# A change to a kernel

A Trainium2 kernel in Tile. Each change is traced through the code before it is run; then its result is given, and at the end why.

## The inputs

From the reference program:

~~~python
D_MODEL = 1024
BATCH = 1
SEQ = 512
DEPTH = 4
N_MIXERS = 3
CHUNK = 64
LN_EPS = 1e-5
RMS_EPS = 1e-6
L2_EPS = 1e-6
DN_ALPHA = (2 * DEPTH) ** 0.25
DN_BETA = (8 * DEPTH) ** -0.25
D_FF = ((8 * D_MODEL + 3 * 256 - 1) // (3 * 256)) * 256
GDN_DK = 128
GDN_DV = 128
GDN_HEADS = D_MODEL // GDN_DK
GDN_KEY = GDN_HEADS * GDN_DK
GDN_VAL = GDN_HEADS * GDN_DV
GDN_CONV = 4
GDN_QKV = 2 * GDN_KEY + GDN_VAL
GDN_IN = GDN_QKV + GDN_VAL + 2 * GDN_HEADS
HGRN_DK = 128
HGRN_HEADS = D_MODEL // HGRN_DK
HGRN_DV = D_MODEL // HGRN_HEADS
HGRN_IN = 4 * D_MODEL
GLA_HEADS = 4
GLA_KEY = D_MODEL // 2
GLA_DK = GLA_KEY // GLA_HEADS
GLA_VAL = D_MODEL
GLA_DV = GLA_VAL // GLA_HEADS
GLA_RANK = 16
GLA_TAU = 16.0
GLA_IN = 2 * GLA_KEY + 2 * GLA_VAL + GLA_RANK
N_GDN = (DEPTH + 2) // 3
N_HGRN = (DEPTH + 1) // 3
N_GLA = DEPTH // 3
kernel_name = "hybrid_gdn_hgrn2_gla_deepnorm"
F32 = jnp.float32
~~~

The reference program's inputs, by name, type and shape:

~~~text
x: float32 [1, 512, 1024]
gdn_w_in: float32 [2, 1024, 4112]
gdn_conv_w: float32 [2, 4, 3072]
gdn_a_log: float32 [2, 8]
gdn_dt_bias: float32 [2, 8]
gdn_norm_w: float32 [2, 128]
gdn_w_out: float32 [2, 1024, 1024]
hgrn_w_in: float32 [1, 1024, 4096]
hgrn_lb_logits: float32 [4, 1024]
hgrn_norm_w: float32 [1, 128]
hgrn_w_out: float32 [1, 1024, 1024]
gla_w_in: float32 [1, 1024, 3088]
gla_w_gk2: float32 [1, 16, 512]
gla_b_gk: float32 [1, 512]
gla_norm_w: float32 [1, 256]
gla_w_out: float32 [1, 1024, 1024]
mix_ln_g: float32 [4, 1024]
mix_ln_b: float32 [4, 1024]
ffn_w_in: float32 [4, 1024, 5632]
ffn_w_down: float32 [4, 2816, 1024]
ffn_ln_g: float32 [4, 1024]
ffn_ln_b: float32 [4, 1024]
~~~

## The kernel

This version passes the check below. Parts that the changes do not touch are left out, as marked.

~~~python
from contextlib import ExitStack
from itertools import chain, repeat
import concourse.bass as bass
import concourse.tile as tile
from concourse import mybir
from concourse._compat import with_exitstack
F32 = mybir.dt.float32
F32R = mybir.dt.float32r
I32 = mybir.dt.int32
U8 = mybir.dt.uint8
AF = mybir.ActivationFunctionType
ALU = mybir.AluOpType
AX = mybir.AxisListType
PSUM = bass.MemoryType.PSUM
P = 128
T = 512
D = 1024
NT = T // P
KD = D // P
DEPTH = 4
DFF = 2816
NF = DFF // P
ALPHA = (2 * DEPTH) ** 0.25
LN_EPS = 1e-5
RMS_EPS = 1e-6
L2_EPS = 1e-6
H = 8
DK = 128
SCALE = DK ** -0.5
GLA_H = 4
GLA_TAU = 16.0
RSQRT_MAGIC = float(0x5F3759DF)
class Net:
    def __init__(self, ctx, tc, a, out):
        self.tc, self.nc, self.a, self.out = tc, tc.nc, a, out
        pool = lambda name, bufs, **kw: ctx.enter_context(tc.tile_pool(name=name, bufs=bufs, **kw))
        self.cp = pool("const", 1)
        self.raw = pool("raw", 2)
        self.wsp = pool("wsplit", 4)
        self.xp = pool("xT", 1)
        self.ar = pool("arena", 1)
        self.rawx = pool("rawx", 2)
        self.col = pool("cols", 2)
        self.mid = pool("mid", 1)
        self.dr = pool("dram", 2, space=bass.MemoryType.DRAM)
        self.acc = pool("acc", 4, space=PSUM)
        self.mx = pool("mx", 4, space=PSUM)
        self.n = 0
        self.deferred, self.late, self.lmask = [], [], None
        self.lo_eng = self.nc.vector
        self.xT = tuple(self.xp.tile([P, KD, T], F32R, name=n) for n in ("xTh", "xTl"))
        self.consts()
    def nm(self, s):
        self.n += 1
        return f"{s}_{self.n}"
    NRES = 8
    BUFS = {"st": 22, "sv": 5, "tr": 3, "on": 2, "vz": 6, "yy": 4}
    def t2(self, tag, shape=(P, 512), dt=F32, s="t"):
        return self.ar.tile(list(shape), dt, tag=tag, name=self.nm(s), bufs=self.BUFS[tag])
    def big(self, dt=F32):
        return self.ar.tile([P, 4, 512], dt, tag="nt", name=self.nm("nt"), bufs=2)
    def small(self, shape, dt=F32, tag=None, s="c", bufs=None):
        kw = {"bufs": bufs} if bufs else {}
        return self.col.tile(list(shape), dt, tag=tag or s, name=self.nm(s), **kw)
    def bank(self, pool, shape, s="ps"):
        return pool.tile(list(shape), F32, tag="b", name=self.nm(s))
    def consts(self):
        nc, cp = self.nc, self.cp
        V, G = nc.vector, nc.gpsimd
        c = lambda shape, dt, name: cp.tile(shape, dt, tag=name, name=name)
        self.ident = c([P, P], F32, "ident")
        G.memset(self.ident, 0.0)
        G.affine_select(out=self.ident, in_=self.ident, pattern=[[-1, P]], compare_op=ALU.not_equal,
                        fill=1.0, base=0, channel_multiplier=1)
        self.sel = c([40, H], F32R, "sel")
        V.tensor_tensor(self.sel, self.ident[:40, 0:H], self.ident[:40, 32:32 + H], ALU.add)
        self.ones = c([P, P], F32, "ones")
        G.memset(self.ones, 1.0)
        self.incl = c([P, P], F32, "incl")
        G.affine_select(out=self.incl, in_=self.ones, pattern=[[1, P]], compare_op=ALU.is_ge,
                        fill=0.0, base=0, channel_multiplier=-1)
        self.strict = c([P, P], F32, "strict")
        V.tensor_tensor(self.strict, self.incl, self.ident, ALU.subtract)
        pi = self.t2("sv", (P, 1), I32, s="pi")
        G.iota(pi, pattern=[[0, 1]], base=0, channel_multiplier=1)
        pm = c([P, 1], I32, "pm")
        V.tensor_scalar(pm, pi, 31, None, ALU.bitwise_and)
# ... lines 88 to 93 left out
        G.affine_select(out=self.eye16, in_=self.eye16, pattern=[[1, 16], [-1, 16]],
                        compare_op=ALU.not_equal, fill=1.0, base=0, channel_multiplier=0)
    def level_masks(self):
        V, G = self.nc.vector, self.nc.gpsimd
        xi, pi = (self.t2("sv", (P, P), I32, s="xp") for _ in range(2))
        G.iota(xi, pattern=[[1, P]], base=0, channel_multiplier=0)
        G.iota(pi, pattern=[[0, P]], base=0, channel_multiplier=1)
        V.tensor_tensor(xi, xi, pi, ALU.bitwise_xor)
        xf, tmp = (self.t2("sv", (P, P), s="mt") for _ in range(2))
        V.tensor_copy(xf, xi)
        self.lmask = {}
        for b in (1, 2, 4, 8):
            m = self.cp.tile([P, P // 2], U8, tag=f"lm{b}", name=f"lm{b}")
            V.tensor_scalar(tmp, xf, float(b), None, ALU.is_ge)
            V.tensor_tensor(tmp, tmp, self.strict, ALU.mult)
            odd = lambda t: t.rearrange("p (n e b) -> p n e b", e=2, b=b)[:, :, 1, :]
            V.scalar_tensor_tensor(m.rearrange("p (n b) -> p n b", b=b), odd(xf), float(2 * b), odd(tmp),
                                   ALU.is_lt, ALU.mult)
            self.lmask[b] = m
    def rsqrt(self, dst, x, n, key):
        V = self.nc.vector
        w = self.small([P, 3, n], F32, tag=f"rsq{key}", s="rsq")
        a, b, y = w[:, 0], w[:, 1], w[:, 2]
        V.tensor_scalar(y.bitcast(I32), x.bitcast(I32), -0.5, RSQRT_MAGIC, ALU.mult, ALU.add)
        for it in range(3):
            V.tensor_tensor(a, y, y, ALU.mult)
            V.scalar_tensor_tensor(b, a, -0.5, x, ALU.mult, ALU.mult)
            V.scalar_tensor_tensor(dst if it == 2 else y, b, 1.5, y, ALU.add, ALU.mult)
    def split_w(self, raw, shape, eng=None):
        nc = self.nc
        hi = self.wsp.tile(shape, F32R, tag="hi", name=self.nm("whi"))
        nc.scalar.copy(hi, raw)
        lo = self.wsp.tile(shape, F32R, tag="lo", name=self.nm("wlo"))
        (eng or nc.vector).tensor_tensor(lo, raw, hi.bitcast(F32), ALU.subtract)
        return hi, lo
    def load(self, view, shape):
        raw = self.raw.tile(shape, F32, tag="raw", name=self.nm("wraw"))
        self.nc.sync.dma_start(raw, view)
        return raw
    def funits(self, w, c0, n=2, eng=None):
        raw = self.load(w[:, c0:c0 + n * P].rearrange("(k p) c -> p k c", p=P), [P, KD, n * P])
        for j in range(n):
            yield self.split_w(raw[:, :, j * P:(j + 1) * P], [P, KD, P], eng)
    def narrow(self, view):
        nc = self.nc
        raw = self.mid.tile([P, KD, 16], F32, tag="rawb", name=self.nm("rawb"))
        nc.sync.dma_start(raw, view.rearrange("(k p) c -> p k c", p=P))
        wt = self.t2("sv", (P, KD, 48), F32R, s="wn")
        nc.gpsimd.memset(wt.bitcast(F32), 0.0)
        nc.vector.tensor_copy(wt[:, :, 0:16], raw)
        nc.vector.tensor_tensor(wt[:, :, 32:48], raw, wt[:, :, 0:16].bitcast(F32), ALU.subtract)
        return wt, None
    def proj2(self, w, c0):
        for wt in self.funits(w, c0):
            yield self.proj(wt)
    def mm3(self, out, a, b, start, stop):
        mm = self.nc.tensor.matmul
        (ah, al), (bh, bl) = a, b
        mm(out, ah, bl, start=start, stop=False)
        mm(out, ah, bh, start=False, stop=False)
        mm(out, al, bh, start=False, stop=stop)
    def proj(self, wt, m=P):
        ps = self.bank(self.acc, [P, T], "pj")
        self.proj_cols(ps, wt, slice(0, T), m)
        return ps
    def proj_cols(self, ps, wt, s, m=P):
        (wh, wl), (xh, xl) = wt, self.xT
        if wl is None:
            for k in range(KD):
                for x in (xl, xh):
                    self.nc.tensor.matmul(ps[:m, s], wh[:, k], x[:, k, s], start=k == 0 and x is xl,
                                          stop=k == KD - 1 and x is xh)
            return
        for k in range(KD):
            self.mm3(ps[:m, s], (wh[:, k], wl[:, k]), (xh[:, k, s], xl[:, k, s]), k == 0, k == KD - 1)
    def begin(self, wts):
        yield
        pss = [self.bank(self.acc, [P, T], "pj") for _ in wts]
        for i, (ps, (wt, m)) in enumerate(zip(pss, wts)):
            self.proj_cols(ps, wt, slice(0, 256), m)
            if i < 3:
                yield
        for ps, (wt, m) in zip(pss, wts):
            self.proj_cols(ps, wt, slice(256, 512), m)
        return pss
    def put_xT(self, i, src, e, gb=None):
        nc = self.nc
        xh, xl = self.xT
        ps = self.bank(self.mx, [P, 4, P], "xtp")
        for k in range(4):
            nc.tensor.transpose(ps[:, k], src[:, k * P:(k + 1) * P], self.ident)
        dst = (slice(None), slice(4 * e, 4 * e + 4), slice(i * P, (i + 1) * P))
# ... lines 186 to 197 left out
    def get_x(self):
        x = []
        for i in range(NT):
            x.append([self.t2("st", s="x") for _ in range(2)])
            for e in range(2):
                self.nc.sync.dma_start(x[i][e], self.x_dram[i * P:(i + 1) * P, e * 512:(e + 1) * 512])
        return x
    def early(self, unit):
        while self.late:
            self.late.pop(0)()
        return unit()
    def load_x(self):
        self.x_dram = self.a["x"][0]
        x = []
        def load(i):
            x.append([self.t2("st", s="x") for _ in range(2)])
            for e in range(2):
                self.nc.sync.dma_start(x[i][e], self.x_dram[i * P:(i + 1) * P, e * 512:(e + 1) * 512])
        def tr(i):
            for e in range(2):
                self.put_xT(i, x[i][e], e)
        load(0), load(1)
        with self.tc.manual_schedule(engines={mybir.EngineType.PE, mybir.EngineType.Activation}):
# ... lines 221 to 229 left out
            next(self.nxt)
    def split_w1(self, raw, dst):
        nc = self.nc
        hi, lo = dst
        nc.scalar.copy(hi, raw)
        nc.vector.tensor_tensor(lo, raw, hi.bitcast(F32), ALU.subtract)
        return hi, lo
# ... lines 237 to 254 left out
    def mm_tok(self, ps, i, kt, wt, start, stop):
        s = slice(i * P, (i + 1) * P)
        self.mm3(ps, (kt[0][:, s], kt[1][:, s]), wt, start, stop)
    def vblock(self, w, c0, dst):
        ps = [self.bank(self.acc, [P, 512], "vp") for _ in range(NT)]
        xh, xl = self.xT
        for k, wt in self.kblocks(w[:, c0:c0 + 512], 0, 0, KD):
            for i in range(NT):
                self.mm_tok(ps[i], i, (xh[:, k], xl[:, k]), wt, k == 0, k == KD - 1)
            if k == KD - 1:
                for i in range(NT):
                    self.nc.scalar.copy(dst[:, i], ps[i])
            if k % 2:
                yield
    def down_part(self, kt, w, k0, dh, pool, alpha):
        ps = [self.bank(pool, [P, 512], "dn") for _ in range(NT)]
        k1 = k0 + len(kt)
        for k, wt in self.kblocks(w, dh, k0, k1):
            for i in range(NT):
                self.mm_tok(ps[i], i, kt[k - k0], wt, k == k0, k == k1 - 1)
        for i in range(NT):
            self.add_x(ps[i], i, dh, alpha)
    def add_x(self, ps, i, dh, alpha):
        s = self.x[i][dh]
        self.nc.vector.scalar_tensor_tensor(s, s, alpha, ps, ALU.mult, ALU.add)
        return s
    def down_norm(self, kt, w, k0, pools, alpha, g, b, to_dram, to_out, rtags):
        nc, V = self.nc, self.nc.vector
        n = len(kt)
        lnw = []
        for v in (g, b):
            for e in range(2):
                t = self.t2("vz", s="lnw")
                nc.gpsimd.dma_start(t, v[e * 512:(e + 1) * 512].partition_broadcast(P))
                lnw.append(t)
        if not to_out:
            gb = self.columns(self.rows([v.rearrange("(k p) -> k p", p=P) for v in (g, b)]), "lngb")
        stats = self.small([P, NT, 2, 6], s="bnst")
        self.down_part(kt, w, k0, 0, pools[0], alpha)
        for i in range(NT):
            V.bn_stats(stats[:, i, 0], self.x[i][0])
        ps = [self.bank(pools[1], [P, 512], "dn") for _ in range(NT)]
        kr = n - self.NRES
        for k, wt in self.kblocks(w, 1, k0, k0 + kr):
            for i in range(NT):
                self.mm_tok(ps[i], i, kt[k - k0], wt, k == k0, False)
        res = list(self.kblocks(w, 1, k0 + kr, k0 + n, rtags))
        next(self.nxt)
        if to_dram:
            self.x_dram = self.dr.tile([T, D], F32, tag="xd", name=self.nm("xd"))
        def norm(i):
            V.bn_stats(stats[:, i, 1], self.add_x(ps[i], i, 1, alpha))
            c = self.small([P, 5], s="lnc", bufs=4)
            V.bn_aggr(c[:, 0:2], stats[:, i])
            V.tensor_scalar(c[:, 2:3], c[:, 1:2], LN_EPS, None, ALU.add)
            self.rsqrt(c[:, 3:4], c[:, 2:3], 1, "ln")
            V.scalar_tensor_tensor(c[:, 4:5], c[:, 0:1], -1.0, c[:, 3:4], ALU.mult, ALU.mult)
            for e in range(2):
                r = self.x[i][e]
                if i == NT - 1 and e == 0:
                    V.tensor_scalar(r, r, c[:, 0:1], c[:, 3:4], ALU.subtract, ALU.mult)
                else:
                    nc.scalar.activation(r, r, AF.Identity, bias=c[:, 4:5], scale=c[:, 3:4])
        def affine(i):
            last = to_out and i == NT - 1
            for e in range(2):
                r = self.x[i][e]
                if last:
                    for c, eng in (((slice(0, 512), V),) if e == 0 else ((slice(0, 256), V), (slice(256, 512), nc.gpsimd))):
                        eng.tensor_tensor(r[:, c], r[:, c], lnw[e][:, c], ALU.mult)
                        eng.tensor_tensor(r[:, c], r[:, c], lnw[2 + e][:, c], ALU.add)
                else:
                    (V if to_out and i < 2 else nc.gpsimd).tensor_tensor(r, r, lnw[e], ALU.mult)
                    nc.gpsimd.tensor_tensor(r, r, lnw[2 + e], ALU.add)
                if to_out or to_dram:
                    dst = self.out[0] if to_out else self.x_dram
                    nc.sync.dma_start(dst[i * P:(i + 1) * P, e * 512:(e + 1) * 512], r)
        def down(i, k1, k2):
            for k, wt in res[k1:k2]:
                self.mm_tok(ps[i], i, kt[k - k0], wt, k == k0, k == k0 + n - 1)
        def tr(i):
            for e in range(2):
                self.put_xT(i, self.x[i][e], e, gb)
        with self.tc.manual_schedule(engines={mybir.EngineType.PE}):
            for i in range(NT):
                cut = 0 if to_out or i < 2 else i - 1
                down(i, 0, cut)
                if cut:
                    tr(i - 2)
                down(i, cut, None)
                norm(i)
            if not to_out:
                next(self.nxt)
                tr(2)
                next(self.nxt)
                tr(3)
                next(self.nxt)
        for i in range(NT):
            affine(i)
    def ffn(self, layer, last):
        nc, a = self.nc, self.a
        w_in, w_dn = a["ffn_w_in"][layer], a["ffn_w_down"][layer]
        kt = []
        gu, uu = (self.funits(w_in, c0, eng=self.lo_eng) for c0 in (0, DFF))
        pss = yield from self.begin([(next(gu), P), (next(gu), P), (next(uu), P)])
        pss.append(self.proj(next(uu)))
        def up(f0, f1, pss=None):
            for f in range(f0, f1, 2):
                big = self.big(F32R) if f - f0 < 4 else None
                if pss is None or f > f0:
                    pss = [*self.proj2(w_in, f * P), *self.proj2(w_in, DFF + f * P)]
                for j in range(2):
                    s = self.t2("tr", s="sg")
                    nc.scalar.activation(s, pss[j], AF.Silu)
                    nc.vector.tensor_tensor(s, s, pss[2 + j], ALU.mult)
                    kt.append(self.split_t(s, "vz" if f + j == 11 else "st", big and (big[:, 2 * j], big[:, 2 * j + 1])))
        up(0, 12, pss)
        for dh in range(2):
            self.down_part(kt[:12], w_dn, 0, dh, self.mx, ALPHA)
        up(12, NF)
        self.down_norm(kt[12:], w_dn, 12, (self.mx, self.mx), 1.0, a["ffn_ln_g"][layer], a["ffn_ln_b"][layer],
                       not last, last, ("yy", "sv"))
    def out_proj(self, ys, w, layer):
        def parts():
            for h, y in enumerate(chain(ys, self.flush())):
                hi, lo = self.xT[0][:, h], self.xT[1][:, h]
                self.nc.scalar.copy(hi, y)
                self.nc.vector.tensor_tensor(lo, y, hi.bitcast(F32), ALU.subtract)
                yield hi, lo
        self.x = self.get_x()
        self.down_norm(Lazy(parts(), KD), w, 0, (self.acc, self.mx), ALPHA, self.a["mix_ln_g"][layer],
                       self.a["mix_ln_b"][layer], False, False, ("nt", "sv"))
    def split_t(self, s, tag, dst):
        hi, lo = dst or (self.t2(tag, dt=F32R, s="hhi"), self.t2(tag, dt=F32R, s="hlo"))
        self.nc.scalar.copy(hi, s)
        self.nc.vector.tensor_tensor(lo, s, hi.bitcast(F32), ALU.subtract)
        return hi, lo
    def rows(self, views):
        n = sum(v.shape[0] for v in views)
        st = self.mid.tile([n, P], F32, tag="stage", name=self.nm("stage"))
        r = 0
        for v in views:
            self.nc.gpsimd.dma_start(st[r:r + v.shape[0], :], v)
            r += v.shape[0]
        return st
    def columns(self, st, tag):
        n = st.shape[0]
        ps = self.bank(self.mx, [P, n], "stp")
        self.nc.tensor.transpose(ps, st, self.ident[:n, :n])
        t = self.mid.tile([P, n], F32, tag=tag, name=self.nm(tag))
        self.nc.vector.tensor_copy(t, ps)
        return t
    def tok(self, src, dst=None):
        ps = self.bank(self.mx, [P, NT, P], "tp")
        for i in range(NT):
            self.nc.tensor.transpose(ps[:, i], src[:, i * P:(i + 1) * P], self.ident)
        if dst is not None:
            self.nc.scalar.copy(dst, ps)
        return ps
    def head_stats(self, on, ss, i):
        junk = self.small([P, P], s="junk", bufs=2)
        self.nc.scalar.activation(junk, on, AF.Square, accum_out=ss[:, i:i + 1])
    def finish(self, heads, ss, dv, nw, tag, facs=None):
        nc, V, G = self.nc, self.nc.vector, self.nc.gpsimd
# ... lines 419 to 423 left out
        else:
            V.tensor_scalar(c[:, 0], ss, SCALE * SCALE / dv, RMS_EPS, ALU.mult, ALU.add)
        self.rsqrt(c[:, 1], c[:, 0], n * NT, "o")
        if facs is not None:
            V.scalar_tensor_tensor(c[:, 1], c[:, 1], SCALE, facs[0], ALU.mult, ALU.mult)
        else:
            V.tensor_scalar(c[:, 1], c[:, 1], SCALE, None, ALU.mult)
        todo = [(on, k, e) for k, (ons, gates) in enumerate(heads) for e, on in enumerate(ons)]
        for (on, k, e), eng in zip(todo, (V, G)):
            eng.tensor_tensor(on, on, c[:, 1, k * NT:(k + 1) * NT, None].broadcast_to([P, NT, P]), ALU.mult)
        self.deferred += [(on, nw[e], heads[k][1][e], tag) for on, k, e in todo]
    def flush(self):
        todo, self.deferred = self.deferred, []
        for on, nw, gate, tag in todo:
            pt = self.bank(self.mx, [P, T], "ytp")
            for i in range(NT):
                self.nc.tensor.transpose(pt[:, i * P:(i + 1) * P], on[:, i], self.ident)
            y = self.t2(tag, s="y")
            gate = gate[0][gate[1]]
            self.nc.vector.scalar_tensor_tensor(y, pt, nw, gate, ALU.mult, ALU.mult)
            yield y
    def gdn(self, layer, j):
        nc, a = self.nc, self.a
        V, S, G, mm = nc.vector, nc.scalar, nc.gpsimd, nc.tensor.matmul
        w = a["gdn_w_in"][j]
        wn = self.narrow(w[:, 4096:4112])
        cw = self.rows([a["gdn_conv_w"][j].rearrange("t (f p) -> (t f) p", p=P), a["gdn_norm_w"][j:j + 1, :]])
        par = self.mid.tile([P, 2, H], F32, tag="par", name=self.nm("par"))
        nc.gpsimd.dma_start(par[:, 0], a["gdn_a_log"][j].partition_broadcast(P))
        nc.gpsimd.dma_start(par[:, 1], a["gdn_dt_bias"][j].partition_broadcast(P))
        qu, ku = (self.funits(w, c0, eng=self.lo_eng) for c0 in (0, 1024))
        pb, *pre = yield from self.begin([(wn, 48), (next(qu), P), (next(qu), P), self.early(lambda: (next(ku), P))])
        pre = [pre[:2], (p for p in [pre[2], None])]
        with self.tc.high_priority():
            ba = self.t2("tr", s="ba")
            ba_copy = S.copy(ba[:48], pb[:48])
            pb = self.bank(self.mx, [P, NT, 48], "bat")
            for i in range(NT):
                nc.tensor.transpose(pb[:, i], ba[:48, i * P:(i + 1) * P], self.ident[:48, :48])
            pt = self.small([P, NT, 16], s="bat", bufs=1)
            V.tensor_copy(pt, pb[:, :, 32:48])
            V.tensor_tensor(pt, pt, pb[:, :, 0:16], ALU.add)
            cw = self.columns(cw, "cw")
            HC = H * NT
            names = ["beta", "y", "n", "e", "s", "s2", "p", "G", "Gl", "dl", "gam", "b2", "irk", "fac"]
            cols = self.mid.tile([P, len(names), HC], F32, tag="gcols", name=self.nm("gcols"))
            C = {nme: cols[:, k] for k, nme in enumerate(names)}
            C |= {"eG": C["s"], "neG": C["s2"], "fac2": C["p"]}
            hv = lambda t: t.rearrange("p (h c) -> p h c", c=NT)
            S.activation(hv(C["beta"]), pt[:, :, 0:8].rearrange("p c h -> p h c"), AF.Exp, scale=-1.0)
            V.tensor_scalar(C["beta"], C["beta"], 1.0, None, ALU.add)
            V.reciprocal(C["beta"], C["beta"])
            bc = lambda t: t[:, :, None].broadcast_to([P, H, NT])
            y, n, e, s, s2, p = (C[k] for k in ("y", "n", "e", "s", "s2", "p"))
            V.tensor_tensor(hv(y), pt[:, :, 8:16].rearrange("p c h -> p h c"), bc(par[:, 1]), ALU.add)
            V.scalar_tensor_tensor(n, y, -1.0, y, ALU.mult, ALU.min)
            S.activation(e, n, AF.Exp)
            with self.tc.issue_after(ba_copy.ins):
                S.activation(par[:, 0], par[:, 0], AF.Exp)
            V.tensor_scalar(s2, e, 2.0, None, ALU.add)
            V.reciprocal(s, s2)
            V.tensor_tensor(s, s, e, ALU.mult)
            V.tensor_tensor(s2, s, s, ALU.mult)
            V.tensor_scalar(p, s2, 1.0 / 15.0, None, ALU.mult)
            for k in (13, 11, 9, 7, 5, 3):
                V.scalar_tensor_tensor(p, p, 1.0 / k, s2, ALU.add, ALU.mult)
            V.scalar_tensor_tensor(p, p, 1.0, s, ALU.add, ALU.mult)
            V.tensor_scalar(n, y, 0.0, None, ALU.max)
            V.scalar_tensor_tensor(n, p, 2.0, n, ALU.mult, ALU.add)
            V.scalar_tensor_tensor(hv(e), hv(n), -1.0, bc(par[:, 0]), ALU.mult, ALU.mult)
            pg = self.bank(self.mx, [P, 2, HC], "pg")
            mm(pg[:, 0], self.incl, e, start=True, stop=True)
            mm(pg[:, 1], self.ones, e, start=True, stop=True)
            V.tensor_copy(cols[:, 7:9], pg)
            V.tensor_tensor(C["dl"], C["Gl"], C["G"], ALU.subtract)
            S.activation(C["dl"], C["dl"], AF.Exp)
            S.activation(C["gam"], C["Gl"], AF.Exp)
            S.activation(C["eG"], C["G"], AF.Exp)
            V.tensor_scalar(C["neG"], C["eG"], -1.0, None, ALU.mult)
            pr = self.bank(self.mx, [H, T], "prow")
            for i in range(NT):
                nc.tensor.transpose(pr[:, i * P:(i + 1) * P], hv(C["G"])[:, :, i], self.ident)
            gr = self.mid.tile([40, T], F32R, tag="grh", name=self.nm("gr"))
            G.memset(gr.bitcast(F32), 0.0)
            S.copy(gr[:H], pr)
            V.tensor_tensor(gr[32:32 + H], pr, gr[:H].bitcast(F32), ALU.subtract)
        def conv(ps, tile_no, dst):
            raw = self.rawx.tile([P, T + 3], F32, tag="rawx", name=self.nm("rawx"))
            G.memset(raw[:, 0:3], 0.0)
            S.copy(raw[:, 3:], ps)
            wc = lambda t: cw[:, t * 24 + tile_no:t * 24 + tile_no + 1]
            S.activation(dst, ps, AF.Copy, scale=wc(3))
            silus()
            for t in (2, 1, 0):
                V.scalar_tensor_tensor(dst, raw[:, t:t + T], wc(t), dst, ALU.mult, ALU.add)
            pending.append(dst)
        def silus():
            while pending:
                t = pending.pop()
                S.activation(t, t, AF.Silu)
        pending = []
        ys = []
        NB, NPAR = 4, 2
        def decays(b):
            nt4, dms = self.big().rearrange("p h (c t) -> p h c t", t=P), []
            for lh in range(NB):
                h = b * NB + lh
                gb = self.bank(self.mx, [P, T], "gb")
                mm(gb, self.sel[:, h:h + 1].broadcast_to([40, P]), gr, start=True, stop=True)
                dm = self.t2("st", (P, NT, P), s="dm")
                for i in range(NT):
                    V.tensor_scalar(dm[:, i], gb[:, i * P:(i + 1) * P], hv(C["G"])[:, h, i:i + 1], 0.0,
                                    ALU.subtract, ALU.min)
                S.activation(dm, dm, AF.Exp)
                G.tensor_tensor(nt4[:, lh], dm, self.strict[:, None, :].broadcast_to([P, NT, P]), ALU.mult)
                G.tensor_tensor(dm, dm, self.incl[:, None, :].broadcast_to([P, NT, P]), ALU.mult)
                dms.append(dm)
            return nt4, dms
        ahead = decays(0)
        for b in range(H // NB):
            nt4, dms = ahead
            ss = self.small([P, 2, NB * NT], s="ssqk")
            nb2 = self.small([P, NB * NT], s="nb2")
            st = {}
            for h0 in range(b * NB, b * NB + NB, 2):
                qs, ks = [], []
                for n, (lst, c0, t0) in enumerate(((qs, 0, 0), (ks, 1024, 8))):
                    for e, ps in enumerate(pre[n] if h0 == 0 else self.proj2(w, c0 + h0 * P)):
                        if ps is None:
                            ps = self.proj(next(ku))
                        lst.append(self.t2("st", s="qk"))
                        conv(ps, t0 + h0 + e, lst[-1])
                silus()
                if h0 == NB:
                    ys += self.flush()
                for h in (h0, h0 + 1):
                    q, k = qs[h - h0], ks[h - h0]
                    lh = h - b * NB
                    nt, dm = nt4[:, lh], dms[lh]
                    for src, dst in ((k, nt), (q, dm)):
                        pk = self.bank(self.mx, [P, NT, P], "kk")
                        for i in range(NT):
                            sl = slice(i * P, (i + 1) * P)
                            mm(pk[:, i], k[:, sl], src[:, sl], start=True, stop=True)
                        V.tensor_tensor(dst, pk, dst, ALU.mult)
                    kd = self.t2("st", (P, NT, P), s="kd")
                    for n_src, src in enumerate((k, q)):
                        ptk = self.tok(src)
                        if src is k:
                            V.tensor_tensor(kd, ptk, hv(C["dl"])[:, h, :, None].broadcast_to([P, NT, P]), ALU.mult)
                        for i in range(NT):
                            junk = self.small([P, P], s="junk", bufs=2)
                            S.activation(junk, ptk[:, i], AF.Square,
                                                 accum_out=ss[:, n_src, lh * NT + i:lh * NT + i + 1])
                    st[h] = (k, q, dm, kd)
                bs = slice(h0 * NT, (h0 + 2) * NT)
                ls = slice((h0 - b * NB) * NT, (h0 - b * NB + 2) * NT)
                se = self.small([P, 2, 2 * NT], s="sse")
                rs = self.small([P, 2, 2 * NT], s="rsk")
                V.tensor_scalar(se, ss[:, :, ls], L2_EPS, None, ALU.add)
                self.rsqrt(rs.rearrange("p a b -> p (a b)"), se.rearrange("p a b -> p (a b)"), 4 * NT, "qk")
                V.tensor_tensor(C["b2"][:, bs], rs[:, 0], rs[:, 0], ALU.mult)
                V.tensor_tensor(C["b2"][:, bs], C["b2"][:, bs], C["beta"][:, bs], ALU.mult)
                V.tensor_scalar(nb2[:, ls], C["b2"][:, bs], -1.0, None, ALU.mult)
                for e, eng in enumerate((G, V)):
                    lh = h0 - b * NB + e
                    eng.tensor_tensor(nt4[:, lh], nt4[:, lh],
                                      nb2[:, lh * NT:(lh + 1) * NT, None].broadcast_to([P, NT, P]), ALU.mult)
                V.tensor_copy(C["fac"][:, bs], rs[:, 1])
                V.tensor_tensor(C["fac2"][:, bs], rs[:, 1], rs[:, 1], ALU.mult)
                V.tensor_tensor(C["irk"][:, bs], se[:, 0], rs[:, 0], ALU.mult)
            vz = {}
            def values():
                for h0 in range(b * NB, b * NB + NB, 2):
                    for e, ps in enumerate(self.proj2(w, 2048 + h0 * P)):
                        vf = self.t2("tr", s="vf")
                        conv(ps, 16 + h0 + e, vf)
# ... lines 601 to 604 left out
                        G.tensor_tensor(vk, vk, C["irk"][:, hi, None].broadcast_to([P, NT, P]), ALU.mult)
# ... lines 606 to 618 left out
            def steps(h):
                k, q, am, kd = st[h]
                vk, zg = vz[h]
                U = nt4[:, h - b * NB]
# ... lines 623 to 644 left out
                            V.scalar_tensor_tensor(s_new, st_s, cc("gam", i), w3[:, 2], ALU.mult, ALU.add)
# ... lines 646 to 659 left out
            for g in range(b * NB, b * NB + NB, NPAR):
# ... lines 661 to 665 left out
                self.finish(fin, oss.rearrange("p h i -> p (h i)"), DK, [cw[:, 96:97]], "yy",
                            (C["fac"][:, hsl], C["fac2"][:, hsl]))
                if g == b * NB:
                    ys += self.flush()
        self.out_proj(ys, a["gdn_w_out"][j], layer)
    def solve(self, nt):
        nc = self.nc
        V, S, G, mm = nc.vector, nc.scalar, nc.gpsimd, nc.tensor.matmul
        hc = nt.shape[1]
        sv = lambda shape, s: self.t2("sv", shape, s=s)
        quads = [slice(32 * q, 32 * q + 32) for q in range(4)]
        half = [slice(32 * q, 32 * q + 16) for q in range(4)]
        u = self.small([P, 272], tag="u16", s="u16")
        U = u[:, :256].rearrange("p (i k) -> p i k", k=16)
        G.tensor_copy(U, self.eye16)
        xt = sv((P, 16, 2, 16), "xt")
        for r in quads:
            V.transpose(xt[r].rearrange("p c e s -> p c (e s)"),
                        nt[r, :, r].rearrange("p h (e c) -> p c e h", e=2))
        m = self.small([P, 272], tag="u16", s="m16")
        M = m[:, :256].rearrange("p (i k) -> p i k", k=16)
        V.tensor_scalar(M, xt[:, :, 0], self.hi16[:, 0:1], None, ALU.mult)
# ... lines 688 to 690 left out
        for c in range(1, 8):
            pr = self.small([P, 2, 7, 7], tag="prd", s="prd", bufs=2)
            V.tensor_tensor(pr[:, :, :c, :c], u8[:, :, :c, :c], m8[:, :, c:c + 1, :c].broadcast_to([P, 2, c, c]), ALU.mult)
            V.tensor_reduce(u8[:, :, :c, c], pr[:, :, :c, :c], AX.X, ALU.add)
        pr = sv((P, 8, 8, 8), "pr8")
        z = self.small([P, 8, 8], s="z8", bufs=1)
        V.tensor_tensor(pr, U[:, 0:8, None, 0:8].broadcast_to([P, 8, 8, 8]),
                        M[:, None, 8:16, 0:8].broadcast_to([P, 8, 8, 8]), ALU.mult)
        V.tensor_reduce(z, pr, AX.X, ALU.add)
        V.tensor_tensor(pr, z[:, :, None, :].broadcast_to([P, 8, 8, 8]),
                        U[:, 8:16, 8:16].rearrange("p c j -> p j c")[:, None].broadcast_to([P, 8, 8, 8]), ALU.mult)
        V.tensor_reduce(U[:, 0:8, 8:16], pr, AX.X, ALU.add)
        td, ud = sv((P, hc, 32), "td"), sv((P, hc, 32), "ud")
        for dst, src in ((td, U), (ud, U.rearrange("p s c -> p c s"))):
            V.transpose(dst.rearrange("p h (e c) -> p c e h", e=2), src[:, :, None, :].broadcast_to([P, 16, 2, 16]))
        yield 3
        py = self.bank(self.mx, [P, 2, hc, 16], "iy")
        V.memset(py, 0.0)
        pu = py[:, 1]
        for i in range(hc):
            for q, r in enumerate(half):
                mm(py[r, 0, i], nt[r, i, 32 * q + 16:32 * q + 32], td[r, i, 0:16], start=True, stop=True)
        yt = sv((P, hc, 16), "yt")
        S.copy(yt, py[:, 0])
        yield 1
        for i in range(hc):
            for r in half:
                mm(pu[r, i], yt[r, i], ud[r, i, 16:32], start=True, stop=True)
        V.scalar_tensor_tensor(ud[:, :, 16:32], ud[:, :, 16:32], self.hi16[:, 1:2], pu, ALU.mult, ALU.add)
        V.tensor_scalar(ud[:, :, 0:16], ud[:, :, 0:16], self.hi16[:, 0:1], None, ALU.mult)
        V.transpose(td, ud)
        yield 1
        y2 = sv((P, hc, 32), "y2")
        pu = self.bank(self.mx, [P, hc, 32], "iu")
        py = self.bank(self.mx, [P, hc, 32], "iy")
        for q in (0, 2):
            r1, r2 = quads[q], quads[q + 1]
            for i in range(hc):
                mm(py[r2, i], nt[r1, i, r2], td[r1, i], start=True, stop=True)
            S.copy(y2[r2], py[r2])
        for r in quads:
            G.tensor_copy(nt[r, :, r], ud[r])
        hh = hc // 2
        t64 = [sv((64, hh, 64), "t64") for _ in range(2)]
        for g in range(2):
            G.memset(t64[g][0:32, :, 32:64], 0.0)
            for r in quads[:2]:
                S.copy(t64[g][r, :, r], td[r, g * hh:(g + 1) * hh])
        yield 1
        for q in (0, 2):
            r1, r2 = quads[q], quads[q + 1]
            for i in range(hc):
                mm(pu[r1, i], y2[r2, i], ud[r2, i], start=True, stop=True)
            if q == 0:
                for g in range(2):
                    V.transpose(t64[g][32:64, :, 0:32], pu[r1, g * hh:(g + 1) * hh])
            V.tensor_copy(nt[r1, :, r2], pu[r1])
        yield 1
        lo, up = slice(0, 64), slice(64, P)
        for g in range(2):
            y3 = sv((P, hh, 64), "y3")
# ... lines 752 to 763 left out
        V, S, G, mm = nc.vector, nc.scalar, nc.gpsimd, nc.tensor.matmul
        am = self.t2("st", (P, NT, P), s="am")
        ps = self.bank(self.mx, [P, NT, P], "sd")
# ... lines 767 to 809 left out
    def decay_chains(self, heads):
        V, mm = self.nc.vector, self.nc.tensor.matmul
# ... lines 812 to 819 left out
        for i in range(NT):
            for e, (q, am, pt, kt, v) in enumerate(heads):
                mm(ob[e][:, i], am[:, i], v[:, i], start=True, stop=i == 0)
                if i > 0:
                    sn = self.small([P, P], s="Sst", bufs=5)
                    if i == 1:
                        V.tensor_copy(sn, su[e][:, 0])
                    else:
                        V.scalar_tensor_tensor(sn, st[e], pt[:, i - 1:i], su[e][:, i - 1], ALU.mult, ALU.add)
                    st[e] = sn
                    mm(ob[e][:, i], q[:, i * P:(i + 1) * P], sn, start=False, stop=True)
                self.nc.scalar.copy(ons[e][:, i], ob[e][:, i])
                self.head_stats(ons[e][:, i], ss[:, e], i)
        return ons, ss
    def hgrn(self, layer, j):
        nc, a = self.nc, self.a
        V, S = nc.vector, nc.scalar
# ... lines 837 to 840 left out
        c = self.mid.tile([P, 4, H], F32, tag="par", name=self.nm("lbc"))
        mxv, sm, lb, oml = (c[:, k] for k in range(4))
        V.tensor_tensor(mxv, lg[:, 0], lg[:, 1], ALU.max)
        for l in range(2, DEPTH):
            V.tensor_tensor(mxv, mxv, lg[:, l], ALU.max)
        V.tensor_tensor(lg, lg, mxv[:, None, :].broadcast_to([P, DEPTH, H]), ALU.subtract)
        S.activation(lg, lg, AF.Exp)
        V.tensor_tensor(sm, lg[:, 0], lg[:, 1], ALU.add)
        for l in range(2, DEPTH):
            V.tensor_tensor(sm, sm, lg[:, l], ALU.add)
        V.reciprocal(mxv, sm)
        V.tensor_tensor(lg, lg, mxv[:, None, :].broadcast_to([P, DEPTH, H]), ALU.mult)
        V.tensor_copy(lb, lg[:, 0])
        for l in range(1, layer + 1):
            V.tensor_tensor(lb, lb, lg[:, l], ALU.add)
        V.tensor_tensor(lb, lb, lg[:, 0], ALU.subtract)
        V.tensor_scalar(oml, lb, -1.0, 1.0, ALU.mult, ALU.add)
        if self.lmask is None:
            self.level_masks()
        fu, qu = (self.funits(w, c0, eng=self.lo_eng) for c0 in (1024, 0))
        pre = yield from self.begin([(next(fu), P), (next(fu), P), (next(qu), P)])
        ys = []
        for h0 in range(0, H, 2):
            hd = [[], []]
            for e, pf in enumerate(pre[:2] if h0 == 0 else self.proj2(w, 1024 + h0 * P)):
                h = h0 + e
                f, k = self.t2("sv", s="f"), self.t2("st", s="k")
                S.activation(f, pf, AF.Sigmoid)
                S.activation(k, pf, AF.Sigmoid, scale=-1.0)
                V.tensor_scalar(f, f, oml[:, h:h + 1], lb[:, h:h + 1], ALU.mult, ALU.add)
                V.tensor_scalar(k, k, oml[:, h:h + 1], None, ALU.mult)
                hd[e] += [f, k]
            for e, pq in enumerate((p or self.proj(next(qu)) for p in (pre[2], None)) if h0 == 0
                                   else self.proj2(w, h0 * P)):
                q = self.t2("st", s="q")
                S.activation(q, pq, AF.Sigmoid)
                V.tensor_tensor(q, q, pq, ALU.mult)
                hd[e].append(q)
            def heads():
                gens = [self.decay_head(hd[e][2], hd[e][1], hd[e][0], res[e]) for e in range(2)]
                while gens:
                    gens = [g for g in gens if next(g, 0) is None]
                    yield
            def gates():
                for g0 in (h0 - 2, h0):
                    for pr in self.proj2(w, 3072 + g0 * P):
                        zg = self.t2("vz", s="zg")
                        S.activation(zg, pr, AF.Sigmoid)
                        V.tensor_tensor(zg, zg, pr, ALU.mult)
                        zgs.append(zg)
                        yield
                    if g0 < h0:
                        ys.extend(self.flush())
            res = [[], []]
            if h0 % 4 == 0:
                ys += self.flush()
                vb, zgs = self.big(), []
            weave(heads(), gates() if h0 % 4 else self.vblock(w, 2048 + h0 * P, vb), 2)
            vks = [vb[:, :, (h % 4) * P:(h % 4 + 1) * P] for h in (h0, h0 + 1)]
            ons, ss = self.decay_chains([(hd[e][2], *res[e], vks[e]) for e in range(2)])
            self.finish([([on], [(zgs, (h0 + e) % 4)]) for e, on in enumerate(ons)], ss.rearrange("p h i -> p (h i)"), P,
                        [cw[:, 32:33]], "st")
        self.out_proj(ys, a["hgrn_w_out"][j], layer)
    def gla(self, layer, j):
        nc, a = self.nc, self.a
        V, S, G, mm = nc.vector, nc.scalar, nc.gpsimd, nc.tensor.matmul
        w = a["gla_w_in"][j]
        cw = self.columns(self.rows([a["gla_b_gk"][j].rearrange("(h p) -> h p", p=P),
                                     a["gla_norm_w"][j].rearrange("(e p) -> e p", p=P)]), "cw")
        wn = self.narrow(w[:, 3072:3088])
        w2 = self.mid.tile([48, 512], F32, tag="grh", name=self.nm("w2"))
        G.memset(w2, 0.0)
        for r in (0, 32):
            nc.gpsimd.dma_start(w2[r:r + 16], a["gla_w_gk2"][j])
        if self.lmask is None:
            self.level_masks()
        ku, qu = (self.funits(w, c0, eng=self.lo_eng) for c0 in (512, 0))
        pb, *pre = yield from self.begin([(wn, 48), (next(ku), P), (next(ku), P), (next(qu), P)])
        pre = {512: pre[:2], 0: (p or self.proj(next(qu)) for p in (pre[2], None))}
# ... lines 920 to 922 left out
        for h0 in range(0, GLA_H, 2):
# ... lines 924 to 945 left out
                def gates():
                    for g0 in (h0, h0 + 1):
                        for pr in self.proj2(w, 2048 + 2 * g0 * P):
                            zg = self.t2("vz", s="zg")
                            S.activation(zg, pr, AF.Silu)
                            zgs.append(zg)
                            yield
                        if g0 == h0:
                            ys.extend(self.flush())
# ... lines 955 to 963 left out
class Lazy(list):
    def __init__(self, items, n):
        self.items, self.n = items, n
    def __len__(self):
        return self.n
    def __getitem__(self, i):
        while list.__len__(self) <= i:
            self.append(next(self.items))
        return list.__getitem__(self, i)
def weave(main, fill, every):
    n = 0
    for _ in main:
        n += 1
        if n % every == 0:
            next(fill, None)
    for _ in fill:
        pass
INPUTS = ["x", "gdn_w_in", "gdn_conv_w", "gdn_a_log", "gdn_dt_bias", "gdn_norm_w", "gdn_w_out",
# ... lines 982 to 999 left out
def kernel(**inputs):
# ... lines 1001 to 1005 left out
    for name in INPUTS:
        v = np.ascontiguousarray(inputs[name])
        arrays[f"in_{name}"] = v
        aps[name] = nc.dram_tensor(f"in_{name}", v.shape, mybir.dt.from_np(v.dtype), kind="ExternalInput").ap()
    out = nc.dram_tensor("out_0", (1, T, D), F32, kind="ExternalOutput").ap()
# ... lines 1011 to 1015 left out
~~~

## The check

Each version is built for the chip and then run in the instruction-level simulator with its race detector on. The run must end, and the outputs must be finite and agree with the reference within bounds. A version can fail by a data race, a semaphore race, a deadlock, NaN or inf, wrong values, a read of memory that it has not written, or a refusal by the build. The simulator fills memory that was never written with NaN and refuses most reads of bytes that still belong to an earlier tile. Tile gives a tile its slot at its first write; tiles of one tag take their slots in the order in which the code first writes them, while other ready work may be reordered; a deadlock over slots is found when the kernel is built. The race detector takes semaphore waits and drains, with what follows from them, as order. Queue order serves between TensorE's matmuls and transposes, except in the row-tile case below; on another engine it does not order a compute instruction's write after an earlier compute instruction's read, whatever the distance. It also counts as data races, when nothing orders them, two engines on one PSUM bank and 32-partition quadrant, reads included; two matmuls from different row tiles of one tiling mode into one bank and quadrant; and two Pool instructions in which different Q7 cores both read or both write the same 16 partitions, the cores being counted from each operand's start partition. A wait on an engine's compute instruction covers its earlier compute instructions. Most reads of SBUF or PSUM bytes last written under another tensor's name are refused, padding included.

## Change 1, to the kernel above

~~~diff
--- before.py
+++ after.py
@@ -39,7 +39,6 @@
         self.wsp = pool("wsplit", 4)
         self.xp = pool("xT", 1)
         self.ar = pool("arena", 1)
-        self.rawx = pool("rawx", 2)
         self.col = pool("cols", 2)
         self.mid = pool("mid", 1)
         self.dr = pool("dram", 2, space=bass.MemoryType.DRAM)
@@ -304,27 +303,34 @@
             self.x_dram = self.dr.tile([T, D], F32, tag="xd", name=self.nm("xd"))
         def norm(i):
             V.bn_stats(stats[:, i, 1], self.add_x(ps[i], i, 1, alpha))
-            c = self.small([P, 5], s="lnc", bufs=4)
+            c = self.small([P, 7], s="lnc", bufs=4)
+            mean, var, vx, rstd, shift, y, z = (c[:, k:k + 1] for k in range(7))
             V.bn_aggr(c[:, 0:2], stats[:, i])
-            V.tensor_scalar(c[:, 2:3], c[:, 1:2], LN_EPS, None, ALU.add)
-            self.rsqrt(c[:, 3:4], c[:, 2:3], 1, "ln")
-            V.scalar_tensor_tensor(c[:, 4:5], c[:, 0:1], -1.0, c[:, 3:4], ALU.mult, ALU.mult)
+            V.tensor_scalar(vx, var, LN_EPS, None, ALU.add)
+            V.tensor_scalar(y.bitcast(I32), vx.bitcast(I32), -0.5, RSQRT_MAGIC, ALU.mult, ALU.add)
+            if to_out and i == NT - 1:
+                for e in range(2):
+                    V.scalar_tensor_tensor(self.x[i][e], self.x[i][e], mean, lnw[e], ALU.subtract, ALU.mult)
+            for k in (3.0, 12.0, 768.0):
+                V.tensor_scalar(z, y, y, vx, ALU.mult, ALU.mult)
+                V.scalar_tensor_tensor(y, z, -k, y, ALU.add, ALU.mult)
+            V.tensor_scalar(rstd, y, -1.0 / 8192, None, ALU.mult)
+            if to_out and i == NT - 1:
+                for e in range(2):
+                    V.scalar_tensor_tensor(self.x[i][e], self.x[i][e], rstd, lnw[2 + e], ALU.mult, ALU.add)
+                return
+            V.scalar_tensor_tensor(shift, mean, 1.0 / 8192, y, ALU.mult, ALU.mult)
             for e in range(2):
                 r = self.x[i][e]
                 if i == NT - 1 and e == 0:
-                    V.tensor_scalar(r, r, c[:, 0:1], c[:, 3:4], ALU.subtract, ALU.mult)
+                    V.tensor_scalar(r, r, mean, rstd, ALU.subtract, ALU.mult)
                 else:
-                    nc.scalar.activation(r, r, AF.Identity, bias=c[:, 4:5], scale=c[:, 3:4])
+                    nc.scalar.activation(r, r, AF.Identity, bias=shift, scale=rstd)
         def affine(i):
-            last = to_out and i == NT - 1
             for e in range(2):
                 r = self.x[i][e]
-                if last:
-                    for c, eng in (((slice(0, 512), V),) if e == 0 else ((slice(0, 256), V), (slice(256, 512), nc.gpsimd))):
-                        eng.tensor_tensor(r[:, c], r[:, c], lnw[e][:, c], ALU.mult)
-                        eng.tensor_tensor(r[:, c], r[:, c], lnw[2 + e][:, c], ALU.add)
-                else:
-                    (V if to_out and i < 2 else nc.gpsimd).tensor_tensor(r, r, lnw[e], ALU.mult)
+                if not (to_out and i == NT - 1):
+                    nc.gpsimd.tensor_tensor(r, r, lnw[e], ALU.mult)
                     nc.gpsimd.tensor_tensor(r, r, lnw[2 + e], ALU.add)
                 if to_out or to_dram:
                     dst = self.out[0] if to_out else self.x_dram
@@ -356,8 +362,7 @@
         w_in, w_dn = a["ffn_w_in"][layer], a["ffn_w_down"][layer]
         kt = []
         gu, uu = (self.funits(w_in, c0, eng=self.lo_eng) for c0 in (0, DFF))
-        pss = yield from self.begin([(next(gu), P), (next(gu), P), (next(uu), P)])
-        pss.append(self.proj(next(uu)))
+        pss = yield from self.begin([(next(u), P) for u in (gu, gu, uu, uu)])
         def up(f0, f1, pss=None):
             for f in range(f0, f1, 2):
                 big = self.big(F32R) if f - f0 < 4 else None
@@ -507,15 +512,17 @@
             G.memset(gr.bitcast(F32), 0.0)
             S.copy(gr[:H], pr)
             V.tensor_tensor(gr[32:32 + H], pr, gr[:H].bitcast(F32), ALU.subtract)
-        def conv(ps, tile_no, dst):
-            raw = self.rawx.tile([P, T + 3], F32, tag="rawx", name=self.nm("rawx"))
-            G.memset(raw[:, 0:3], 0.0)
-            S.copy(raw[:, 3:], ps)
+        def conv(ps, tile_no, dst, keep=True):
+            if not keep:
+                src = self.t2("vz", s="raw")
+                S.copy(src, ps)
+                ps = src
             wc = lambda t: cw[:, t * 24 + tile_no:t * 24 + tile_no + 1]
             S.activation(dst, ps, AF.Copy, scale=wc(3))
             silus()
             for t in (2, 1, 0):
-                V.scalar_tensor_tensor(dst, raw[:, t:t + T], wc(t), dst, ALU.mult, ALU.add)
+                n = T - 3 + t
+                V.scalar_tensor_tensor(dst[:, T - n:], ps[:, :n], wc(t), dst[:, T - n:], ALU.mult, ALU.add)
             pending.append(dst)
         def silus():
             while pending:
@@ -532,11 +539,11 @@
                 mm(gb, self.sel[:, h:h + 1].broadcast_to([40, P]), gr, start=True, stop=True)
                 dm = self.t2("st", (P, NT, P), s="dm")
                 for i in range(NT):
-                    V.tensor_scalar(dm[:, i], gb[:, i * P:(i + 1) * P], hv(C["G"])[:, h, i:i + 1], 0.0,
-                                    ALU.subtract, ALU.min)
-                S.activation(dm, dm, AF.Exp)
-                G.tensor_tensor(nt4[:, lh], dm, self.strict[:, None, :].broadcast_to([P, NT, P]), ALU.mult)
-                G.tensor_tensor(dm, dm, self.incl[:, None, :].broadcast_to([P, NT, P]), ALU.mult)
+                    S.activation(dm[:, i], gb[:, i * P:(i + 1) * P], AF.Relu, scale=-1.0, bias=hv(C["G"])[:, h, i:i + 1])
+                S.activation(dm, dm, AF.Exp, scale=-1.0)
+                for dst, base in ((nt4[:, lh], -1), (dm, 0)):
+                    G.affine_select(out=dst, in_=dm, pattern=[[0, NT], [1, P]], compare_op=ALU.is_ge, fill=0.0,
+                                    base=base, channel_multiplier=-1)
                 dms.append(dm)
             return nt4, dms
         ahead = decays(0)
@@ -552,7 +559,7 @@
                         if ps is None:
                             ps = self.proj(next(ku))
                         lst.append(self.t2("st", s="qk"))
-                        conv(ps, t0 + h0 + e, lst[-1])
+                        conv(ps, t0 + h0 + e, lst[-1], h0 > 0)
                 silus()
                 if h0 == NB:
                     ys += self.flush()
@@ -705,7 +712,7 @@
             V.transpose(dst.rearrange("p h (e c) -> p c e h", e=2), src[:, :, None, :].broadcast_to([P, 16, 2, 16]))
         yield 3
         py = self.bank(self.mx, [P, 2, hc, 16], "iy")
-        V.memset(py, 0.0)
+        S.activation(py.rearrange("p a h c -> p (a h c)"), self.ident[:, None, :].broadcast_to([P, 4, P]), AF.Copy, scale=0.0)
         pu = py[:, 1]
         for i in range(hc):
             for q, r in enumerate(half):
@@ -858,7 +865,7 @@
         if self.lmask is None:
             self.level_masks()
         fu, qu = (self.funits(w, c0, eng=self.lo_eng) for c0 in (1024, 0))
-        pre = yield from self.begin([(next(fu), P), (next(fu), P), (next(qu), P)])
+        pre = yield from self.begin([(next(u), P) for u in (fu, fu, qu, qu)])
         ys = []
         for h0 in range(0, H, 2):
             hd = [[], []]
@@ -870,8 +877,7 @@
                 V.tensor_scalar(f, f, oml[:, h:h + 1], lb[:, h:h + 1], ALU.mult, ALU.add)
                 V.tensor_scalar(k, k, oml[:, h:h + 1], None, ALU.mult)
                 hd[e] += [f, k]
-            for e, pq in enumerate((p or self.proj(next(qu)) for p in (pre[2], None)) if h0 == 0
-                                   else self.proj2(w, h0 * P)):
+            for e, pq in enumerate(pre[2:] if h0 == 0 else self.proj2(w, h0 * P)):
                 q = self.t2("st", s="q")
                 S.activation(q, pq, AF.Sigmoid)
                 V.tensor_tensor(q, q, pq, ALU.mult)
~~~

### Trace

1. The hunks in the diff's order, except that `hgrn`'s, the last there, are listed with `ffn`'s.
 - Pool `rawx` is removed.
 - `norm`: `lnc` grows from 5 to 7 columns, the Newton iteration is scaled and inlined, and the last output tile's affine moves into `norm`.
 - `affine`: the split branch goes; GpSimd does every tile except that last one.
 - `ffn` and `hgrn`: four units go to `begin` instead of three plus a later `proj`; `hgrn` reads `pre[2:]`.
 - `conv`: the padded copy goes; taps read `ps` in PSUM, or a `vz` copy when `keep` is false.
 - `decays`: ScalarE Relu and Exp, then two `affine_select`s replace the mask products.
 - `solve`: `py` is zeroed by a ScalarE Copy with scale 0.

2. Is the scaled Newton iteration right? A true step is y' = y(1.5 − 0.5xy²), so (xy² − 3)y = −2y'.
 - k = 3 gives Y = −2y1.
 - Then z = 4xy1², and (z − 12)(−2y1) = −8(xy1² − 3)y1 = 16y2.
 - Then z = 256xy2², and (z − 768)·16y2 = 4096·(−2y3) = −8192y3.
 - `V.tensor_scalar(rstd, y, -1.0 / 8192, ...)` restores y3, and `shift` = mean·y/8192 = −mean·rstd.

 The signs and the constants agree.

3. Who writes the `c` columns first? `bn_aggr` writes 0:2, then `vx`, then `y` through its I32 view of the same tile, then `z`, `y`, `rstd`, `shift`. Each is written before it is read. Both pointer scalars of `V.tensor_scalar(z, y, y, vx, ...)` are fp32, which meets the Trainium skill's shared-dtype rule for two `[P, 1]` scalars. The read-after-write into a scalar operand is hazardous on VectorE without a wait, but Tile tracks these accesses through the one tile and places the wait.

4. Last output tile, i = 3: x = (x − mean)·`lnw[e]`, then x·rstd + `lnw[2 + e]`. `lnw` is appended as g0, g1, b0, b1, so the indices are right. `return` precedes the ordinary normalisation. `affine(3)` skips arithmetic and only issues the output DMA, behind VectorE's write by a tracked dependency. For i = 0, 1, 2 GpSimd does both operations in place from partition 0, so each core reads and writes only its own 16 partitions.

5. Does `begin` with four entries yield the right number of times? With three entries it yields once, then at i = 0, 1, 2: four in all. With four it yields at the same places, as i = 3 fails `if i < 3`. The callers in `down_norm` step: after `res`, before `tr(2)`, before `tr(3)`, after `tr(3)`. The fourth unit's columns 0:256 and all columns 256:512 therefore follow `tr(3)`. First halves use columns from tiles 0 and 1, transposed inside the loop at i = 2 and 3. TensorE's schedule is unchanged up to the final resume.

6. Could four split weights lock up `wsp`, whose `bufs` is 4? The four `hi` and four `lo` tiles are written at the first resume. Earlier `wsp` tiles belong to matmuls that come before `begin`'s `proj_cols`. `put_xT` and `norm`'s printed lines take none. The slots are freed by the `proj_cols` calls, the second for each unit being its last use, which need no further `wsp` tile. `raw` holds two tiles, one per `funits` generator, each yielding two units. `kblocks` is left out, but its printed calls come before. There are four `acc` banks for four `pss`, and formerly the later `proj` took the fourth. In `hgrn`, `pre[:2]` are the f units and `pre[2:]` the q units, in order. No cycle appears.

7. Are `conv`'s shifts right? Formerly dst[j] gained w_t·x[j + t − 3]. Now n = 509 + t.
 - t = 2: n = 511, dst[:, 1:] takes ps[:, :511].
 - t = 1: n = 510, offset 2.
 - t = 0: n = 509, offset 3.

 The early columns lose only terms that were multiplied by the zero pad. The values match, and no unwritten column is read.

8. Is there a PSUM conflict in `conv`? ScalarE reads `ps` in `S.activation(dst, ps, AF.Copy, ...)` and VectorE then reads the same bank. Two reads by two engines on one bank and quadrant collide, as the Trainium skill says of PSUM. But each VectorE operation has `dst` as input, which the activation wrote, so its wait orders it after the activation. In the `keep=False` path the copy into `src` precedes the activation on ScalarE, and VectorE touches only SBUF. Each VectorE operation has only one PSUM tensor input; `dst` is in SBUF.

9. Are slots safe in `conv`? The old code also held `ps` until `dst` had its slot, since the activation read `ps`; now three VectorE operations are added after it, needing nothing more than `dst` and `cw`. The `keep=False` calls occur only at h0 = 0: four `vz` tiles out of 6 slots, each freed after its own taps. In layer 3 the prior `lnw` tiles use `vz` and are freed by `affine`, which does not wait on this `conv`. `values` is partly left out; its printed `conv` call takes the default `keep=True`.

10. `decays`: Relu(−gb + G) = max(G − gb, 0), and Exp with scale −1 gives exp(min(gb − G, 0)), the old value. The bias is a `[P, 1]` fp32 column of `cols`, written by `V.tensor_copy(cols[:, 7:9], pg)`. The selects test t − p − 1 ≥ 0 for `nt4`, which is `strict`, and t − p ≥ 0 for `dm`, which is `incl`. The pattern `[[0, NT], [1, P]]` repeats per block, matching `[P, NT, P]`. `nt4` is written from `dm` before `dm` is overwritten in place; both operands start at partition 0, and Tile carries the write-after-read. GpSimd touches SBUF only.

11. `solve`: `py` is `[P, 2, hc, 16]`. `xt` of `(P, 16, 2, 16)` takes `h` = hc from `nt`, so hc = 16 and the flattened output is 512 columns. The input `[P, 4, P]` has 512 elements too. `ident` is finite, so the scaled copy is 0 everywhere, including the upper 16 partitions of each quadrant that `S.copy(yt, py[:, 0])` reads without a matmul writing them. A 4-byte write from ScalarE to PSUM is legal, and the matmuls follow it through the same tile. The matmuls use `start=True`, so a ScalarE write leaving the bits alone does no harm.

12. Would unequal shapes, `[P, 512]` against `[P, 4, 128]`, be refused? Element counts agree and the hardware patterns carry both forms; the Trainium skill does not say whether the builder compares dimensions. No printed line shows a refusal.

13. `rawx` shows no printed use besides the removed one, and about 4 KiB per partition is freed. Nothing traced reaches a fault. The riskiest new access is VectorE's read of `ps` after ScalarE's, closed by `dst` as an input of each tap. The remaining doubt is the zeroing activation's shapes. The forecast is that the version will pass.

Verdict before the run: it passes the check (chance of passing: 82 in 100).

### Result

The version passed the check.

## Why change 1 passed

A near version produced NaN or inf:

~~~text
NonfiniteError: dt.float32@gb_213_1520_set:[[512, 128], [1, 128]]_acted has 1268 nonfinite elements, 7.7392578125%
~~~

From that version to this one (the hunks that bear on the fault; 10 others are left out):

~~~diff
--- before.py
+++ after.py
@@ -532,5 +540,6 @@
                 dm = self.t2("st", (P, NT, P), s="dm")
                 for i in range(NT):
-                    S.activation(dm[:, i], gb[:, i * P:(i + 1) * P], AF.Exp, bias=hv(C["nG"])[:, h, i:i + 1])
+                    S.activation(dm[:, i], gb[:, i * P:(i + 1) * P], AF.Relu, scale=-1.0, bias=hv(C["G"])[:, h, i:i + 1])
+                S.activation(dm, dm, AF.Exp, scale=-1.0)
                 for dst, base in ((nt4[:, lh], -1), (dm, 0)):
                     G.affine_select(out=dst, in_=dm, pattern=[[0, NT], [1, P]], compare_op=ALU.is_ge, fill=0.0,
~~~

The place where it could most easily have broken is the decay in `decays`. `G` is a running sum of `e`, which `hv(e)` makes as −1 times a softplus times `par[:, 0]`, an exponential, so `G` falls with position. For the entries above the diagonal band that are kept, gb − G is at most 0. For the masked ones it is positive and can be large.

The near version ran `AF.Exp` on gb plus `nG` with no clamp. In fp32 a large positive argument gives inf. Its message names a `gb` tensor, `_acted`, with 1268 nonfinite elements, 7.739% of 16384, which is one 128 by 128 block: one `dm[:, i]` activation. The later `affine_select` would have filled those places, but the check stops at the activation's own output.

This version computes `AF.Relu, scale=-1.0, bias=hv(C["G"])`, that is max(G − gb, 0), and then `AF.Exp, scale=-1.0`. The exponent is never above 0, so the result lies in 0 to 1. This equals the old `ALU.subtract, ALU.min` form. The rule comes from the code's arithmetic and the message.

On a chip. No chip run of this version is shown, and a pass in the simulator leaves that open.

The trace in hindsight. The forecast was right. Step 10 decided it: max(G − gb, 0) followed by Exp with scale −1 is exp(min(gb − G, 0)). It did not say that the clamp is what keeps masked entries finite, and the last step ranked other accesses as riskiest.

Step 11's "so hc = 16" holds: in `"p h (e c) -> p c e h"` h fills the last axis of `xt`, 16, so hc = 16 does follow, and 2·16·16 = 512 stands. Recounted, step 2's 16 and 8192 and step 7's 511, 510, 509 hold.

Step 6 rested on left-out `kblocks` and `put_xT`, step 9 on `values`. The pass settles step 12's shape doubt and the slot doubts for the build and simulator.

To carry over. When a mask is moved after an exponential, or a mask product becomes a select, check that the exponent is still clamped for the entries to be masked, since the simulator rejects inf at the activation's own output even if a later select discards it.
